# A change to a kernel

A Trainium2 kernel in raw Bass. Each change is traced through the code before it is run; then its result is given, and at the end why.

## The inputs

From the reference program:

~~~python
D_MODEL = 1024
BATCH = 1
SEQ = 512
DEPTH = 2
CHUNK = 64
Q_BLOCK = 128
HEAD_DIM = 64
N_HEADS_DIFF = 4
DIFF_V_DIM = 2 * HEAD_DIM
N_HEADS_SB = 8
N_HEADS_FOX = 8
W_DIFF = N_HEADS_DIFF * DIFF_V_DIM
W_SB = N_HEADS_SB * HEAD_DIM
W_FOX = N_HEADS_FOX * HEAD_DIM
D_MIX = W_DIFF + W_SB + W_FOX
ROT_DIM = HEAD_DIM // 4
ROPE_THETA = 500000.0
NORM_EPS = 1e-6
IN_SPLITS = [W_DIFF, W_DIFF, W_DIFF, W_DIFF,
             W_SB, W_SB, W_SB, W_SB,
             W_FOX, W_FOX, W_FOX, W_FOX,
             N_HEADS_FOX]
D_IN = sum(IN_SPLITS)
GRID_W = 64
CTX_LEN = 256
N_MIXERS = 4
EPS = 1e-6
NEG_INF = -1e30
F32 = jnp.float32
HY_ORDER = 2
HY_SHORT = 3
HY_EMB = 33
HY_FFN = 64
HY_FAST_DECAY = 0.3
HY_SLOW_DECAY = 1.5
HY_TARGET = 1e-2
HY_SHIFT = 0.05
SW_HQ = 16
SW_HKV = 4
SW_REP = SW_HQ // SW_HKV
SW_HD = 64
SW_WINDOW = 128
SW_BLOCK = SW_WINDOW
ROPE_BASE = 10000.0
GD_H = 8
GD_DK = 128
GD_DV = 128
GD_QK = GD_H * GD_DK
GD_V = GD_H * GD_DV
GD_CONV = 3
GD_CHUNK = 64
def setup_inputs(seed=0):
    out = dict(first_inputs(seed))
    for name, value in second_inputs(seed + 1).items():
        if name != "x":
            out[name + "_2"] = value
    return out
def setup_inputs(seed=0):
    import zlib
    import numpy as np
    out = dict(_drawn_inputs(seed))
    spreads = {}
    factors = {'diff_subln': 3.566,
     'ctx_2': 4.753,
     'ada_b_2': 3.944,
     'norm1_w_2': 8.0,
     'norm2_w_2': 39.707,
     'final_norm_w_2': 8.675,
     'hy_b_in_2': 7.938,
     'hy_short_b_2': 7.566,
     'hy_ffn_b1_2': 5.915,
     'hy_ffn_b2_2': 4.331,
     'hy_sin_freq_2': 8.0,
     'hy_b_out_2': 64.0,
     'sw_sink_2': 8.0}
    for name, (base, spread) in spreads.items():
        noise = np.random.default_rng([zlib.crc32(name.encode()), seed]).standard_normal(out[name].shape)
        drawn = base * np.exp(spread * noise) if base else spread * noise
        out[name] = jnp.asarray(drawn.astype(out[name].dtype))
    for name, factor in factors.items():
        out[name] = (out[name] * factor).astype(out[name].dtype)
    return out
~~~

## The kernel

This version passes the check below. Parts that the changes do not touch are left out, as marked.

~~~python
from contextlib import ExitStack
import math
import numpy as np
import concourse.bass as bass
from concourse import mybir
F32 = mybir.dt.float32
BF16 = mybir.dt.bfloat16
U32 = mybir.dt.uint32
ALU = mybir.AluOpType
ACT = mybir.ActivationFunctionType
AX_X = mybir.AxisListType.X
P = 128
# ... lines 13 to 16 left out
DEPTH = 2
# ... lines 18 to 20 left out
N_EXP = 16
# ... lines 22 to 31 left out
    at = 0
# ... lines 33 to 90 left out
    def __init__(self, at=0):
        self.at = at
# ... lines 93 to 108 left out
        self.last = None
# ... lines 110 to 113 left out
        self.last = (self.sems[sem], self.counts[sem])
# ... lines 115 to 123 left out
    A.counts = {}
    A.last = None
# ... lines 126 to 141 left out
def build(nc, a, out):
    with ExitStack() as ctx:
# ... lines 144 to 163 left out
        ID_, ON_, GV_, LV_, LS_, MOD_ = (total.take(P), total.take(P), total.take(N_GV), total.take(N_LV),
                                         total.take(DEPTH * N_LV), total.take(2 * 96))
# ... lines 166 to 201 left out
        def mod(layer, which, k, side):
            at = MOD_ + layer * 96 + (which * KD + k) * 2 + side
# ... lines 204 to 211 left out
        class Stream:
            def __init__(self, e):
                self.e, self.n = e, 0
            def load(self, src):
# ... lines 216 to 218 left out
                if self.n in (DEPTH * N_HYB + 4, DEPTH * N_HYB + 5):
                    self.e.wait_ge(S["mod_used"], DEPTH * MOD_SLOTS)
# ... lines 221 to 241 left out
        MOD_SLOTS = 24
        MOD_FIRST = 20
        H_PHASES = 3
        HY_SLOTS = [12 + 4 * (T // P // 2), 12 + 4 * (TC // P // 2) + 2 * 4]
        PHASES_TO_SWA = 1 + DEPTH * H_PHASES + 4 + 2
        SLOT_OPEN = {s: PHASES_TO_SWA + (1 if s == WSLOTS else 2 if s < WSLOTS + 7 else 3) for s in range(WSLOTS, WSLOTS + XSLOTS)}
        BEFORE_FIRST = DEPTH * N_HYB + sum(HY_SLOTS)
        FIRST_RING = [(BEFORE_FIRST + i) % WSLOTS for i in range(WSLOTS)] + list(range(WSLOTS + 2, WSLOTS + 7)) + [LATE, WSLOTS + 1]
        FIRST_OPEN = PHASES_TO_SWA - 2
        PLACE = [n % 4 for n in range(DEPTH * N_HYB)] + [n % WSLOTS for n in range(DEPTH * N_HYB, BEFORE_FIRST)]
# ... lines 252 to 257 left out
        for s_ in range(WSLOTS, WSLOTS + XSLOTS + 1):
            first_open = FIRST_OPEN + (1 if s_ in (LATE, WSLOTS + 1) else 0)
            for begin, phase_ in ((BEFORE_FIRST, first_open), (BEFORE_LAST, SLOT_OPEN.get(s_))):
                here = [n for n in range(begin, begin + 12 * N_EXP) if PLACE[n] == s_]
                if here:
                    OPENED[here[0]] = phase_
        LANDED, FREED, seen = [], [], {}
        for n, s_ in enumerate(PLACE):
# ... lines 266 to 270 left out
        def sp_load_x(e):
            for i, sem in enumerate(X_IN):
                e.dma_start(XT[:, 2 * i:2 * i + 2, :], a["x"][:, 2 * i:2 * i + 2, :]).then_inc(S[sem], 16)
        def act_setup(A):
            e = A.e
            loads = [(v(ID_, P), a["k_ident"]), (v(GV_, N_GV), a["k_gvec"]), (v(LS_, DEPTH * N_LV), a["k_lvec"])]
# ... lines 277 to 280 left out
            for i, sem in enumerate(X_IN):
# ... lines 282 to 285 left out
        def dve_setup(A):
# ... lines 287 to 290 left out
            for i, sem in enumerate(X_IN):
# ... lines 292 to 308 left out
        def act_norm(A, src, sq, rs, n, bank, turn, loads=(), summed=False):
# ... lines 310 to 323 left out
        def pe_sums(bank, x, start, stop, at=0):
# ... lines 325 to 330 left out
        def pe_spread(A, rs, n, banks, at=0):
            rows = P // (n // P)
            for g, bank in enumerate(banks):
# ... lines 334 to 336 left out
        def spread(banks, at=0):
# ... lines 338 to 340 left out
        def pe_norm(A, sq, rs, n, bank, turn, banks=None):
# ... lines 342 to 377 left out
        SEVEN = [4 * c + t for c in (1, 3, 4, 5, 7, 8, 9, 11) for t in (0, 2)]
        SEVEN_V = [4 * c for c in (2, 6, 10)]
        BLOCKS = sorted(SEVEN + SEVEN_V)
        HWHO = ["seven" if j // 2 * 2 in SEVEN or j // 4 * 4 in SEVEN_V else "dve" if (w == "v" or t % 2) else "act" for j, (_, w, t) in enumerate(HK)]
# ... lines 382 to 393 left out
        for l in range(DEPTH):
            units = []
            for j in range(len(HK)):
                units += products_of(j) if j in BLOCKS else [(j, 0, 0)] if HWHO[l][j] != "seven" else []
            bank_of = {unit: n % 7 for n, unit in enumerate(units[2 * l:])}
# ... lines 399 to 401 left out
            SAME_BANK.append({unit: [x for x in units[:n] if bank_of[x] == bank_of[unit]][-1:] for n, unit in enumerate(units)})
        ALL_PRODUCTS = [unit for j in BLOCKS for unit in products_of(j)]
        PRODUCT_NO = {unit: n + 1 for n, unit in enumerate(ALL_PRODUCTS)}
        COPIED_NO = {unit: n + 1 for n, unit in enumerate(x for x in ALL_PRODUCTS if x[1] == 0)}
        READ_NO = {unit: n + 1 for n, unit in enumerate(x for x in ALL_PRODUCTS if x[1])}
# ... lines 407 to 410 left out
        def bank_taken(l, unit):
            for x in SAME_BANK[l][unit]:
                if x[0] not in BLOCKS:
                    return [hyb_written(l, x[0])]
                return [(S["product_read"], READ_NO[x]) if x[1] else (S["copied"], COPIED_NO[x])]
            return []
        def seven(l, unit):
            return ps[:, UNIT_BANK[l][unit], 0:256]
        def wide_quarter(s, i, j):
            return Wc[s][:, 4 * j:4 * j + 4, 256 * i:256 * i + 256]
        def quarter(s, t, i, j):
            return Wc[s][:, 4 * j:4 * j + 4, (t + i) * P:(t + i + 1) * P]
        def right(i, j):
            return HTL[:, 4 * i:4 * i + 4, 256 * j:256 * j + 256]
        def left(pair, i):
            return LEFT[(4 * pair + i) % 6]
        def pool_hyb_proj(A, l):
            gp = nc.gpsimd.tensor_tensor
            def made(out, x, y, op, sem):
                if A.last:
                    A.e.wait_ge(*A.last)
                gp(out, x, y, op).then_inc(A.mark(sem), 1)
            A.last, A.counts = None, {}
            A.e.wait_ge(S["h_ready"], KD)
            made(RIGHT[0], right(0, 1), right(0, 0), ALU.subtract, "data_folded")
            made(RIGHT[1], right(1, 1), RIGHT[0], ALU.subtract, "data_folded")
            made(RIGHT[2], right(1, 1), right(0, 1), ALU.subtract, "data_folded")
            made(RIGHT[3], right(1, 0), RIGHT[1], ALU.subtract, "data_folded")
            free = [0] * 6
            for j in BLOCKS:
                n, t = l * N_HYB + j // 4 * 2, j % 4
                for half in range(2):
                    A.e.wait_ge(S[f"w_in{PLACE[n + half]}"], LANDED[n + half])
                s = PLACE[n]
                if j in SEVEN_V:
                    x, places = [WIDE_LEFT[i] for i in (1, 2, 0, 2)], ((2, 3), (4, 5), (0, 1), (4, 5))
                    w = lambda i, k: wide_quarter(s, i, k)
                else:
                    pair = SEVEN.index(j)
                    x, places = [left(pair, i) for i in range(4)], [((4 * pair + i) % 6,) for i in range(4)]
                    w = lambda i, k: quarter(s, t, i, k)
                SUMS = ((w(1, 0), w(1, 1), ALU.add, 2), (x[0], w(0, 0), ALU.subtract, 1),
                        (w(0, 0), w(1, 0), ALU.subtract, 3), (w(0, 1), x[1], ALU.subtract, 5))
                for i, (one, two, op, product) in enumerate(SUMS):
                    until = max(free[place] for place in places[i])
                    if until:
                        A.e.wait_ge(S["product"], until)
                    made(x[i], one, two, op, "filter_folded")
                    for place in places[i]:
                        free[place] = PRODUCT_NO[j, product, 1 if j in SEVEN_V else 0]
        def pe_seven(A, l, j, s):
            first = 4 * BLOCKS.index(j)
            if j in SEVEN_V:
                SL = [WIDE_LEFT[i] for i in (1, 2, 0, 2)]
                w = lambda i, k: wide_quarter(s, i, k)
            else:
                SL = [left(SEVEN.index(j), i) for i in range(4)]
                w = lambda i, k: quarter(s, j % 4, i, k)
            PRODUCTS = ((w(0, 0), right(0, 0), 0), (SL[1], RIGHT[1], 2), (SL[0], RIGHT[0], 0), (SL[2], RIGHT[2], 3),
                        (w(0, 1), right(1, 0), 0), (SL[3], right(1, 1), 4), (w(1, 1), RIGHT[3], 0))
            for unit in products_of(j):
                _, i, u = unit
                x, y, folded = PRODUCTS[i]
                for sem, count in bank_taken(l, unit):
                    A.e.wait_ge(sem, count)
                if folded and u == 0:
                    A.e.wait_ge(S["filter_folded"], first + folded)
                if j == BLOCKS[0] and i == 1:
                    A.e.wait_ge(S["data_folded"], 4)
                for k in range(4):
                    if j in SEVEN_V:
                        m = mm(seven(l, unit), y[:, k, u * P:(u + 1) * P], x[:, k, :], start=(k == 0), stop=(k == 3))
                    else:
                        m = mm(seven(l, unit), x[:, k, :], y[:, k, :], start=(k == 0), stop=(k == 3))
                    if unit == (j, 0, 0) and j % 4 == 0 and k == 0:
                        m.then_inc(S["w_used"], 2)
                m.then_inc(A.mark("product"), 1)
        def corners(j, u):
            if j in SEVEN_V:
                tiles = hyb_dest(j + u), hyb_dest(j + 2 + u)
                return [[tile[:, 256 * i:256 * i + 256] for tile in tiles] for i in range(2)]
            return [[hyb_dest(j + i)[:, 256 * k:256 * k + 256] for k in range(2)] for i in range(2)]
        def act_seven(A, l, j):
            for unit in products_of(j):
# ... lines 495 to 500 stand in the diff
                for x in (hyb_dest(j), hyb_dest(j + 1)):
                    act(x, x, fn, scale=scale).then_inc(A.mark(), 1)
        def dve_seven(A, l, j):
            def add(out, unit, x, sem="product_read"):
                A.e.wait_ge(S["product"], PRODUCT_NO[unit])
                tt(out, seven(l, unit), x, ALU.add).then_inc(A.mark(sem), 1)
            for unit in products_of(j):
                _, i, u = unit
                C = corners(j, u)
                if i == 1:
                    A.e.wait_ge(S["copied"], COPIED_NO[j, 0, u])
                    add(C[1][0], unit, C[0][0])
                if i == 2:
                    if u == 0:
                        A.e.wait_ge(S["product_read"], READ_NO[j, 1, 1 if j in SEVEN_V else 0])
                    add(C[0][1], unit, C[1][0])
                if i == 3:
                    if u == 0:
                        A.e.wait_ge(S["product_read"], READ_NO[j, 2, 1 if j in SEVEN_V else 0])
                    add(C[1][1], unit, C[0][1], None)
                    add(C[1][0], unit, C[1][0])
                if i == 4:
                    add(C[0][0], unit, C[0][0])
                if i == 5:
                    add(C[0][1], unit, C[0][1])
                if i == 6:
                    if u == 0:
                        A.e.wait_ge(S["product_read"], READ_NO[j, 5, 1 if j in SEVEN_V else 0])
                    add(C[1][0], unit, C[1][0])
                if j in SEVEN_V:
                    if u == 1 and i in (2, 3, 4):
                        yield
                elif i == 3:
                    yield
        def hyb_dest(j):
            kind, w, t = HK[j]
            return {"q": QT, "k": KT, "g": GT, "v": VN}[w][:, kind * 4 + t, :]
        NORM_BANKS = ((3, 4, 5, 6), (1, 2, 3, 4))
        def pe_hyb_proj(A, st, l):
            if l:
                s = st.get()
                for k in range(KD):
                    m = mm(ps[:, EARLY_BANKS[1], :], Wc[s][:, k, P:2 * P], EARLY[:, k, :], start=(k == 0), stop=(k == KD - 1))
                    if k == 2:
                        A.e.wait_ge(S["inverted"], 1)
                        pe_spread(A, RS, T, NORM_BANKS[1])
                m.then_inc(A.mark("psum_full"), 1)
            else:
                A.e.wait_ge(S["inverted"], 1)
                pe_spread(A, RS, T, NORM_BANKS[0])
            for j in range(2 * l, len(HK)):
                if j % 4 == 0:
                    s = st.get()
                if HWHO[l][j] == "seven":
                    if j in BLOCKS:
                        pe_seven(A, l, j, s)
                    if j == 28:
                        pe_lambda(A)
                    if j % 4 == 3 and j < len(HK) - 1:
                        st.next()
                    continue
                for sem, count in bank_taken(l, (j, 0, 0)):
                    A.e.wait_ge(sem, count)
                if l and j == 3:
                    A.e.wait_ge(S["dve_out"], 2)
                kind, w, t = HK[j]
                bank = hyb_bank(l, j)
                for k in range(KD):
                    if j == 2 * l:
                        A.e.wait_ge(S["h_ready"], k + 1)
                    m = mm(ps[:, bank, :], Wc[s][:, k, t * P:(t + 1) * P], HTL[:, k, :], start=(k == 0), stop=(k == KD - 1))
                    if k == 0 and j % 4 == 0 and j:
                        m.then_inc(S["w_used"], 2)
                m.then_inc(A.mark("psum_full"), 1)
                if j == 3:
                    A.e.wait_ge(S["const2_in"], 16)
                    for k in range(KD):
                        r = 32 * (k % 4)
                        m = mm(ps[r:r + 8, 7, :], WFF[:, k, :], HTL[:, k, :], start=(k < 4), stop=(k >= 4))
                    m.then_inc(A.mark("f_ready"), 1)
                if j % 4 == 3 and j < len(HK) - 1:
                    st.next()
            st.done(A)
            end_phase(A)
        def pe_lambda(A):
# ... lines 586 to 592 stand in the diff
            if products[l] is None:
                A.e.wait_ge(S["m_ready"], 1)
            if b % 2 == 0 and z == 0:
                A.e.wait_ge(S[f"mod_in{slot % 2}"], 16 * (slot // 2 + 1))
            w = Wm[slot % 2][:, b % 2, :]
            again = (layer, b, z + 1) in MOD_OPS
            if again and products[l]:
                A.e.wait_ge(*products[l])
            stt(PRODUCT if again else w, w, 1.0, C_ROWS[:, z, :], ALU.mult, ALU.mult, accum_out=mod(layer, b // KD, b % KD, z))\
                .then_inc(S["mod_used"] if b % 2 and not again else A.mark(), 1)
            if again:
                products[l] = A.last
        def dve_mod_bias(A):
            A.e.wait_ge(S["mod_used"], DEPTH * MOD_SLOTS)
            for layer in range(DEPTH):
                at = LS_ + layer * N_LV + LAYER_COLS["ada_b"][0]
                for z, n in ((0, 48), (1, 48 if layer == 0 else 16)):
                    x = v(MOD_ + layer * 96, 48, 2)[:, 0:n, z]
                    tt(x, x, M[:, at:at + n], ALU.add).then_inc(A.mark(), 1)
        SQ = v(QT_, KD, 512)
        RS = v(TMP_, 512)
        def act_hyb_proj(A, l):
            e = A.e
            act_root(A, RS[:, 0:P], ps[:, 7, 0:P], D)
            wff = a["w_ff"][bass.ds(l, 1)].rearrange("o p n -> (o p) n")
            e.dma_start(v(WFF_, KD * 8), wff).then_inc(S["const2_in"], 16)
            for dst, src in ((v(CT_, 1024), a["k_rope"]), (v(TMP_ + 512, 512), a["k_masks"])):
                e.dma_start(dst, src).then_inc(S["const_in"], 16)
            e.dma_start(v(VN_ + 8 * 512, WCH), a["c_rows"]).then_inc(S["i_ready"], 16)
            for j in range(len(HK)):
                if j == 2:
                    A.e.wait_ge(S["i_ready"], 16)
                    act(v(VN_ + 8 * 512, WCH), v(VN_ + 8 * 512, WCH), ACT.Silu).then_inc(A.mark("m_ready"), 1)
                if j in BLOCKS:
                    act_seven(A, l, j)
                elif HWHO[l][j] == "act":
                    A.e.wait_ge(S["psum_full"], hyb_full(l, j))
                    fn = {"g": ACT.Silu}.get(HK[j][1], ACT.Copy)
                    act(hyb_dest(j), ps[:, hyb_bank(l, j), :], fn, scale=0.125 if HK[j][1] == "q" else 1.0)\
# ... lines 632 to 637 stand in the diff
                if j == 11:
                    FT = SMALLROW
                    A.e.wait_ge(S["b_ready"], 1)
                    act(FT[1], FT[1], ACT.Exp, scale=-1.0).then_inc(A.mark(), 1)
                    A.e.wait_ge(*A.last)
                    act(FT[1], FT[1], ACT.Ln, bias=MISC[0:8, 1:2]).then_inc(A.mark("c_ready"), 1)
            A.e.wait_ge(S["const_in"], 32)
            end_phase(A)
        def dve_forget_arguments(A):
            FT = SMALLROW
            A.e.wait_ge(S["f_ready"], 1)
            ts(FT[0], ps[0:8, 7, :], lv("f_bias", p=8), None, ALU.add).then_inc(A.mark(), 1)
            A.e.wait_ge(*A.last)
            for r in (32, 64, 96):
                tt(FT[0], ps[r:r + 8, 7, :], FT[0], ALU.add).then_inc(A.mark(), 1)
                A.e.wait_ge(*A.last)
            ts(FT[1], FT[0], -1.0, None, ALU.mult).then_inc(A.mark(), 1)
            A.e.wait_ge(*A.last)
            tt(FT[1], FT[1], FT[0], ALU.max).then_inc(A.mark("b_ready"), 1)
            ts(FT[0], FT[0], 0.0, None, ALU.min).then_inc(A.mark(), 1)
            A.e.wait_ge(*A.last)
        def dve_forget_sums(A):
            FT = SMALLROW
            A.e.wait_ge(S["c_ready"], 1)
            tt(FT[0], FT[0], FT[1], ALU.subtract).then_inc(A.mark(), 1)
            nc.vector.memset(M[:, BIAS_:BIAS_ + 256], 0.0).then_inc(A.mark(), 1)
            tt(HOT, IDENT[:, 0:8], IDENT[:, 32:40], ALU.add).then_inc(A.mark(), 1)
            A.e.wait_ge(*A.last)
            tt(HOT, HOT, IDENT[:, 64:72], ALU.add).then_inc(A.mark(), 1)
            nc.vector.tensor_tensor_scan(FT[1], one_col[0:8].to_broadcast([8, 512]), FT[0], 0.0, ALU.mult, ALU.subtract).then_inc(A.mark(), 1)
            A.e.wait_ge(*A.last)
            nc.vector.tensor_copy(HOTS, HOT.unsqueeze(2).to_broadcast([P, 8, P])).then_inc(A.mark(), 1)
            nc.vector.tensor_copy(BIAS[0:8], FT[1]).then_inc(A.mark(), 1)
            A.e.wait_ge(*A.last)
            tt(FT[0], FT[1], BIAS[0:8], ALU.subtract).then_inc(A.mark(), 1)
            A.e.wait_ge(*A.last)
            nc.vector.tensor_copy(TB, FT[0]).then_inc(A.mark(), 1)
            A.e.wait_ge(*A.last)
            tt(FT[0], FT[0], TB, ALU.subtract).then_inc(A.mark(), 1)
            nc.vector.tensor_copy(BIAS[32:40], TB).then_inc(A.mark(), 1)
            A.e.wait_ge(*A.last)
            nc.vector.tensor_copy(BIAS[64:72], FT[0]).then_inc(A.mark(), 1)
        SMALLROW = [v(TMP_, 512, p=8), v(TMP_ + 512, 512, p=8)]
        def dve_hyb_proj(A, l):
            LSV = v(LS_, DEPTH, N_LV)
            nc.vector.tensor_copy(v(LV_, N_LV), LSV[:, bass.ds(l, 1), :].rearrange("p o n -> p (o n)")).then_inc(A.mark(), 1)
            dve_invert(A, RS, 1)
            A.e.wait_ge(S["spread"], 1)
            for k in range(KD):
                stt(blocks(HTL[:, k, :]), blocks(XT[:, k, :]), lv("g_pre", k), spread(NORM_BANKS[l]), ALU.mult, ALU.mult).then_inc(A.mark("h_ready"), 1)
            A.e.wait_ge(S["const_in"], 32)
            nc.vector.tensor_copy(half_words(MASK_, 4 * P), v(TMP_ + 512, 512)).then_inc(A.mark(), 1)
            tt(SMALL[:, 0:1], lv("lam_vec", 0), lv("lam_vec", 1), ALU.mult).then_inc(A.mark(), 1)
            tt(SMALL[:, 1:2], lv("lam_vec", 2), lv("lam_vec", 3), ALU.mult).then_inc(A.mark(), 1)
            tt(SMALL[:, 8:9], lv("subln"), lv("one_minus"), ALU.mult).then_inc(A.mark(), 1)
            for j in range(len(HK)):
                if j in BLOCKS:
                    steps = dve_seven(A, l, j)
                    next(steps)
                elif HWHO[l][j] == "seven":
                    next(steps, None)
                elif HWHO[l][j] == "dve":
                    out = ps[:, hyb_bank(l, j), :]
                    if hyb_full(l, j):
                        A.e.wait_ge(S["psum_full"], hyb_full(l, j))
                    if j < 2 * l:
                        if j == 0:
                            nc.vector.tensor_copy(blocks(ROOTS), spread(NORM_BANKS[l])).then_inc(A.mark(), 1)
                            A.e.wait_ge(*A.last)
                        ins = stt(hyb_dest(j), out, 0.125, ROOTS, ALU.mult, ALU.mult)
                    elif HK[j][1] == "q":
                        ins = ts(hyb_dest(j), out, 0.125, None, ALU.mult)
                    else:
                        ins = nc.vector.tensor_copy(hyb_dest(j), out)
                    ins.then_inc(A.mark("dve_out"), 1)
                if j == 7:
# ... lines 714 to 722 stand in the diff
                        dve_mod_bias(A)
                    dve_forget_sums(A)
            A.e.wait_ge(S["a_ready"], 1)
            tt(SMALL[:, 4:5], SMALL[:, 3:4], SMALL[:, 2:3], ALU.subtract).then_inc(A.mark(), 1)
            A.e.wait_ge(*A.last)
            tt(SMALL[:, 5:6], SMALL[:, 4:5], lv("lam_init"), ALU.subtract).then_inc(A.mark(), 1)
            end_phase(A)
        def rope_tile(r):
            return (QT, KT)[r // 4][:, r % 4, :]
        def half_swaps(dst, src):
            return [(dst[r:r + 32], src[r ^ 32:(r ^ 32) + 32]) for r in (0, 32, 64, 96)]
        def act_rope(A, l, r):
            if r:
                A.e.wait_ge(S["g_ready"], r)
            A.e.wait_ge(*hyb_written(l, r))
            for n, (dst, src) in enumerate(half_swaps(RT, rope_tile(r))):
                act(dst, src, ACT.Copy).then_inc(A.mark("e_ready" if n == 3 else None), 1)
        def dve_rope(A, r):
            x = rope_tile(r)
            A.e.wait_ge(S["e_ready"], r + 1)
            tt(RT, RT, ROPE[:, 1, :], ALU.mult).then_inc(A.mark(), 1)
            tt(x, x, ROPE[:, 0, :], ALU.mult).then_inc(A.mark(), 1)
            A.e.wait_ge(*A.last)
            tt(x, x, RT, ALU.add).then_inc(A.mark("g_ready"), 1)
        RT = v(GT_ + 11 * 512, 512)
        HEADS = [(kind, pair) for kind in range(3) for pair in range(4)]
        UN = [(kind, pair, i) for kind, pair in HEADS for i in range(NQ)]
        LAG = 3
        def weights_t(hh):
            if HEADS[hh][0] == 0:
                return v(HT_ + hh % 2 * 2048, 1, 2048)
            if hh % 2 == 0:
                return v(HT_, 2, 2048)
            return v(KT_, (VN_ - KT_) // 2048 + 1, 2048)[:, ::(VN_ - KT_) // 2048, :]
        def pe_attn(A):
            for s in range(len(UN) + LAG):
                if s < len(UN):
                    kind, pair, i = UN[s]
                    if s >= 2:
                        A.e.wait_ge(S["probs"], s - 1)
                    kw = (i + 1) * P
                    b0 = 2 * (s % 2)
                    tile = 4 * kind + pair
                    for c in range(2):
                        r = 64 * c
                        mm(ps[:, b0 + c, 0:kw], QT[r:r + 64, tile, i * P:kw], KT[r:r + 64, tile, 0:kw], start=True, stop=False)
                    if kind == 2:
                        for c in range(2):
                            mm(ps[:, b0 + c, 0:kw], HOTS[0:72, 2 * pair + c, :], BIAS[0:72, 0:kw], start=False, stop=False)
                    for c in range(2):
                        m = mm(ps[:, b0 + c, i * P:kw], IDB, MASK[:, kind, :], start=False, stop=True)
                    m.then_inc(A.mark("scores"), 1)
                if s >= LAG:
                    u = s - LAG
                    kind, pair, i = UN[u]
                    done = u - 1 if kind == 0 else u
                    if done > 0:
                        A.e.wait_ge(S["turned_out"], done)
                    A.e.wait_ge(S["weights"], u + 1)
                    lo = 512 - (i + 1) * P if kind == 1 else 0
                    for c in range(1 if kind == 0 else 2):
                        bank = 4 + (u % 2 if kind == 0 else c)
                        for j in range(i + 1):
                            m = tr(ps[:, bank, j * P:(j + 1) * P], P_SETS[u % 4][:, c, lo + j * P:lo + (j + 1) * P], IDENT)
                    m.then_inc(A.mark("turned"), 1)
                    if i == 0 and u > 0:
                        pe_pv(A, u // NQ - 1)
            pe_pv(A, len(HEADS) - 1)
            end_phase(A)
        def pe_pv(A, hh):
            kind, pair = HEADS[hh]
            A.e.wait_ge(S["turned_out"], NQ * (hh + 1))
            if hh >= 2:
                A.e.wait_ge(S["o_out"], hh - 1)
            wt = weights_t(hh)
            wide = P if kind == 0 else 64
            for j in range(NQ):
                for c in range(P // wide):
                    col = pair * P + c * wide
                    m = mm(ps[c * wide:(c + 1) * wide, 6 + hh % 2, j * P:T], VN[:, kind * 4 + j, col:col + wide],
# ... lines 803 to 891 left out
        def pe_hyb_out(A, st, l):
            slot = [st.get(), st.get(2)]
            early = [(n, b) for half in (4, 0) for n in range(2) for b in range(half, half + 4)]
            for n, b in early + [(2, b) for b in range(KD)]:
# ... lines 896 to 898 left out
                if (n, b) == (2, 0):
                    st.next(4)
                    slot.append(st.get())
                for k in range(4):
                    m = mm(ps[:, b, :], Wr[slot[n]][:, k, b * P:(b + 1) * P], GT[:, 4 * c + k, :],
# ... lines 904 to 925 left out
            if l + 1 < DEPTH:
                s = st.get()
            for k in range(KD):
                A.e.wait_ge(S["squares"], 4 + KD + k + 1)
                m = pe_sums(7, SQ[:, k, :], k == 0, k == KD - 1)
                if l + 1 < DEPTH:
# ... lines 932 to 948 left out
        def act_hyb_out(A, l):
            if l == DEPTH - 1:
# ... lines 951 to 962 left out
            for k in range(KD):
                A.e.wait_ge(S["b_ready"], k + 1)
                act(SQ[:, k, :], XT[:, k, :], ACT.Square).then_inc(A.mark("squares"), 1)
                if l + 1 < DEPTH:
                    gain = LS_ + (l + 1) * N_LV + LAYER_COLS["g_pre"][0] + k
                    act(EARLY[:, k, :], XT[:, k, :], ACT.Copy, scale=M[:, gain:gain + 1]).then_inc(A.mark("f_ready"), 1)
            if l == DEPTH - 1:
# ... lines 970 to 996 left out
        def act_mod_norm(A, n, sq, rs, layer, which, turn, bank=7, loads=(), summed=False):
            L, X, H = side(n)
            act_norm(A, X, sq, rs, L, bank, turn, loads, summed)
            for k in range(KD):
                A.e.wait_ge(S["scaled"], (turn - 1) * KD + k + 1)
                act(H[:, k, :], H[:, k, :], ACT.Identity, bias=mod(layer, which, k, n)).then_inc(A.mark("h_ready"), 1)
        def dve_mod_norm(A, n, sq, rs, layer, which, norm, turn, banks, summed=False):
            L, X, H = side(n)
            sc = v(MOD_ + layer * 96, 48, 2)[:, (which + 1) * KD:(which + 2) * KD, n]
# ... lines 1006 to 1008 left out
            stt(g, sc, 1.0, gv(norm, layer * KD, KD), ALU.add, ALU.mult).then_inc(A.mark(), 1)
# ... lines 1010 to 1054 left out
        def window_slot(e, y, n, j):
            at = DEPTH * N_HYB + sum(HY_SLOTS[:y.n]) + 12 + n * y.ne + j
            e.wait_ge(S[f"w_in{PLACE[at]}"], LANDED[at])
            return v(SLOT_AT[PLACE[at]], 4, 512)
        def load_filter_out(e, sem, n, at=0):
# ... lines 1060 to 1064 left out
        def pe_filter(A, y, j, m, bank, at=0):
# ... lines 1066 to 1071 left out
        def dve_filter(A, y, n, j, done, bank, biased=None):
# ... lines 1073 to 1167 left out
        def dve_hy_a(A, y):
            L = y.L
            dve_mod_norm(A, y.n, v(KS_, KD, L), v(y.Q_, L), 0, 0, "norm1", 1, y.norm_banks, summed=not y.n)
            if y.n:
                for z, out_bias in enumerate((OUT_BIAS, OUT_BIAS_C)):
# ... lines 1173 to 1383 left out
        CX_AT = DEPTH * N_HYB + HY_SLOTS[0] + 12
# ... lines 1385 to 1609 left out
        SEL_, HNC_, KEPT_, IO_ = em.take(2 * 1280), em.take(2 * 1024), em.take(1024), em.take(T)
# ... lines 1611 to 1615 left out
        assert DEPTH * N_LV >= 48
# ... lines 1617 to 1626 left out
        GROUP = 4
        AUX_ENGINE = {"x": "act", "xc": "act", "g": "act", "i": "dve", "y": "dve", "yc": "dve"}
        OUTER_BANKS = (3, 0, 1, 2)
        class Moe:
            def __init__(s, layer):
                s.layer = layer
                s.ctx = layer == 0
# ... lines 1634 to 1671 left out
            def chosen(s, n, t, lo, hi):
                if s.ctx:
                    at, first, last = SEL_ + lo // GROUP % 2 * 1280, lo % GROUP, (hi - 1) % GROUP + 1
                    if n:
                        return v(at + 1024, 2, GROUP * CAP_C)[:, t, first * CAP_C:last * CAP_C]
                    return v(at, 4, GROUP * CAP_L)[:, t, first * CAP_L:last * CAP_L]
                x = v(s.SEL_ + lo // 2 % 2 * 512, 4, 2 * CAP_L)
                return x[:, t, lo % 2 * CAP_L:(hi - 1) % 2 * CAP_L + CAP_L]
            def shift(s, k, n):
                return 0.0 if s.ctx else mod(s.layer, 3, k, n)
# ... lines 1682 to 1685 left out
            def plan(s):
                inner = (2, 3, 6) if s.ctx else (2, 3, 4, 5, 6)
                for i in range(4):
                    s.put("first", OUTER_BANKS, "xc" if s.ctx else "x", 0, i)
                if s.ctx:
                    s.put("first", OUTER_BANKS, "i", 1)
# ... lines 1692 to 1730 left out
        def dve_top(A, m_, n, row, turn, done, after_rounds=None, after_count=None):
# ... lines 1732 to 1789 left out
        def pe_gate_shift(A, m_):
            for z in m_.sides:
                for k in range(KD):
                    m = mm(ps[:, 4, 32 * z:32 * z + 32], mod(m_.layer, 3, k, z).to_broadcast([P, P]), m_.RTR[:, k, :],
# ... lines 1794 to 1815 left out
        def pe_gate_rows(A, z, groups, done):
            H = side(z)[2]
            for i, (t, half) in enumerate(groups):
# ... lines 1819 to 1840 left out
        def act_gate_rows(A, m_, z, groups, done):
            HN = m_.side(z)[3]
            A.e.wait_ge(S["e_ready"], z + 1)
            for i, (t, half) in enumerate(groups):
# ... lines 1845 to 1848 left out
        def dve_gate_gain(A, m_):
            for z in m_.sides:
                scale = v(MOD_ + 96 * m_.layer, 48, 2)[:, 4 * KD:5 * KD, z]
                stt(GAINS[z], scale, 1.0, gv("norm2", m_.layer * KD, KD), ALU.add, ALU.mult).then_inc(A.mark("k_ready"), 1)
# ... lines 1853 to 1986 left out
        def act_first_gate(A, m_):
            e = A.e
            e.dma_start(m_.RTR, a["router"][m_.layer].rearrange("p (k n) -> p k n", n=32)).then_inc(S["const_in"], 16)
# ... lines 1990 to 2170 left out
        def act_second_gate(A, m_):
            H = side(0)[2]
            e = A.e
            e.dma_start(m_.RTR, a["router"][m_.layer].rearrange("p (k n) -> p k n", n=32)).then_inc(S["const_in"], 16)
# ... lines 2175 to 2280 left out
        def dve_aux(A, m_, spot):
            for n in m_.spots.get(spot, ()):
# ... lines 2283 to 2288 left out
                if kind == "y":
                    stt(XT[:, j, :], ps[:, bank, :], mod(m_.layer, 5, j, 0), XT[:, j, :], ALU.mult, ALU.add)\
# ... lines 2291 to 2304 left out
                else:
                    for d in range(2):
                        k = 2 * j + d
                        stt(CT[:, k, :], ps[:, bank, 256 * d:256 * d + 256], mod(m_.layer, 5, k, 1), CT[:, k, :], ALU.mult, ALU.add)\
# ... lines 2309 to 2312 left out
        def pe_moe_d(A, m_, st):
            pe_aux(A, m_, "first")
# ... lines 2315 to 2354 left out
        def pe_moe_both(A, m_, st):
# ... lines 2356 to 2380 left out
            pe_aux(A, m_, "first")
# ... lines 2382 to 2442 left out
        def act_moe_d(A, m_):
# ... lines 2444 to 2459 left out
            act_aux(A, m_, "first")
# ... lines 2461 to 2478 left out
        def dve_moe_d(A, m_):
# ... lines 2480 to 2518 left out
            if m_.ctx:
                select(1)
                dve_aux(A, m_, "first")
# ... lines 2522 to 2570 left out
        def act_sw_a(A):
# ... lines 2572 to 2578 left out
            for j, (w, n, t) in enumerate(SWT):
                if j % 2 == 0:
                    A.e.wait_ge(S["psum_full"], j + 1)
                    for i, (dst, src, sc) in enumerate(sw_dests(j)):
# ... lines 2583 to 2600 left out
        def pe_sw_a(A, st):
            pe_norm(A, SQW(T), v(RT2_, T), T, 7, 1, SW_BANKS[0])
            for j, (w, n, t) in enumerate(SWT):
# ... lines 2604 to 2632 left out
        def dve_sw_a(A):
# ... lines 2634 to 2641 left out
            for j in range(len(SWT)):
                if j % 2:
                    A.e.wait_ge(S["psum_full"], j + 1)
                    for i, (dst, src, sc) in enumerate(sw_dests(j)):
# ... lines 2646 to 2652 left out
        def act_sw_rope(A, r):
# ... lines 2654 to 2657 left out
            for n, (dst, x) in enumerate(half_swaps(SW_SWAP[r % 2], SW_ROPE[r])):
# ... lines 2659 to 2688 left out
        TURN_AT = {x: n for n, x in enumerate(TURNS)}
# ... lines 2690 to 2699 left out
        def pe_sw_c(A):
            for s in range(len(SU) + SLAG):
# ... lines 2702 to 2718 left out
                if s < len(SU):
# ... lines 2720 to 2722 left out
                    masked = [(x, 3 if kb < i else 2) for x, kb in enumerate(window(i)) if kb != i]
# ... lines 2724 to 2792 left out
                        nc.vector.tensor_copy(OS[64 * rp:64 * rp + 64, 2 * g:2 * g + 2, i * P:(i + 1) * P], src[:, :, rp, :])\
                            .then_inc(A.mark("o_out" if h and rp else None), 1)
            for s in range(len(SU) + SLAG):
                if s < len(SU):
                    g, i, rp = SU[s]
                    wd = 640 if wide(s) else 512
                    at = 2 * (s % 4)
                    nm, sink = MISC[:, 32 + at:34 + at], MISC[:, 80 + 4 * g + 2 * rp:82 + 4 * g + 2 * rp]
                    A.e.wait_ge(S["scores"], s + 1)
                    both = score_cols(s, 0, 0, 1536).rearrange("p (c n) -> p c n", c=2)[:, :, 0:wd]
                    nc.vector.tensor_reduce(nm, both, AX_X, ALU.max, negate=True).then_inc(A.mark(), 1)
                    A.e.wait_ge(*A.last)
                    tt(nm, nm, sink, ALU.min).then_inc(A.mark(), 1)
                    A.e.wait_ge(*A.last)
                    tt(MISC[:, 48 + at:50 + at], nm, sink, ALU.subtract).then_inc(A.mark("maxima"), 1)
                if 1 <= s <= len(SU):
                    u = s - 1
                    wd = 640 if wide(u) else 512
                    at = 2 * (u % 4)
                    A.e.wait_ge(S["probs"], u + 1)
                    sm = MISC[:, 40 + at:42 + at]
                    tt(sm, sm, MISC[:, 48 + at:50 + at], ALU.add).then_inc(A.mark(), 1)
                    A.e.wait_ge(*A.last)
                    nc.vector.reciprocal(sm, sm).then_inc(A.mark(), 1)
                    A.e.wait_ge(*A.last)
                    for c in range(2):
                        x = PW[u % 4][:, c, 0:wd]
                        ts(x, x, sm[:, c:c + 1], None, ALU.mult).then_inc(A.mark("weights" if c else None), 1)
                u = s - SLAG
                if u >= 4 and u % 4 == 0:
                    evac_o(u // 4 - 1)
            evac_o(len(SU) // 4 - 1)
            end_phase(A)
        FINAL_SQ, FINAL_RS = v(HN1_, KD, T), v(XS1_, P)
        def pe_final(A):
            for k in range(KD):
                A.e.wait_ge(S["squares"], k + 1)
                m = pe_sums(7, FINAL_SQ[:, k, :], k == 0, k == KD - 1)
            m.then_inc(A.mark("stat"), 1)
            A.e.wait_ge(S["inverted"], 1)
            pe_spread(A, FINAL_RS, T, GATE_SPREAD, P)
        def act_final(A, m_):
            act_load_root(A)
            for k in range(KD):
                A.e.wait_ge(*m_.evacuated(m_.jobs.index(("y", N_EXP // 2 - 1, k))))
                act(FINAL_SQ[:, k, :], XT[:, k, :], ACT.Square).then_inc(A.mark("squares"), 1)
            A.e.wait_ge(S["stat"], 1)
            act_root(A, FINAL_RS, ps[:, 7, 0:P], D)
            for k in range(0, KD, 2):
                A.e.wait_ge(S["scaled"], k + 1)
                A.e.dma_start(out[:, k, :], HTL[:, k, :]).then_inc(S["stored"], 16)
            A.e.wait_ge(S["stored"], 16 * KD)
        def sp_final(e):
            for k in range(1, KD, 2):
                e.wait_ge(S["scaled"], k + 1)
                e.dma_start(out[:, k, :], HTL[:, k, :]).then_inc(S["stored"], 16)
            e.wait_ge(S["stored"], 16 * KD)
        def dve_final(A):
            dve_invert(A, FINAL_RS, 1)
            A.e.wait_ge(S["spread"], 1)
            for k in range(KD):
                stt(blocks(HTL[:, k, :]), blocks(XT[:, k, :]), gv("final", k), spread(GATE_SPREAD, P), ALU.mult, ALU.mult)\
                    .then_inc(A.mark("scaled"), 1)
            A.e.wait_ge(*A.last)
        MOES = [Moe(0), Moe(1)]
        @block.sync
        def _(sp):
            st = Stream(sp)
            sp_load_x(sp)
            def experts(layer):
                for e in range(N_EXP):
                    for c in range(12):
                        st.load(a["moe_w"][layer, e, c])
            for l in range(DEPTH):
                wi, wo = (a[n][bass.ds(l, 1)] for n in ("w_in", "w_out"))
                def project(c):
                    for half in range(2):
                        st.load(wi[:, 2 * c + half].rearrange("o p n -> (o p) n"))
                def modulate(slot):
                    if slot >= 2:
                        sp.wait_ge(S["mod_used"], slot - 1)
                    sp.dma_start(v(SLOT_AT[4 + slot % 2], WCH), a["ada_w_2"][slot // MOD_SLOTS, slot % MOD_SLOTS])\
                        .then_inc(S[f"mod_in{slot % 2}"], 16)
                first, last = ((0, MOD_FIRST), (MOD_FIRST, DEPTH * MOD_SLOTS))[l]
                project(0)
                for c in range(1, 12):
                    project(c)
                    if c <= 8:
                        for slot in range(first + (last - first) * (c - 1) // 8, first + (last - first) * c // 8):
                            modulate(slot)
                for c in range(6):
                    st.load(wo[:, c].rearrange("o p n -> (o p) n"))
            for y in HYENAS:
                for c in range(12):
                    st.load(a["hy_w_in_2"][c])
                for c, _o in UNITS:
                    for j in range(y.ne):
                        st.load(a[f"k_win_{y.tag}"][c * y.ne + j])
                for c in list(range(4)) * (2 * y.n):
                    st.load(a["hy_w_out_2"][c])
            experts(0)
            for c in range(6):
                st.load(a["sw_w_in_2"][c])
            for c in range(4):
                st.load(a["sw_w_out_2"][c])
            experts(1)
            S.phase = PHASES_TO_SWA + 3
            sp_final(sp)
        @block.tensor
        def _(e):
            A = Engine(e, "pe", S)
            st = Stream(e)
            pe_setup(A)
            for l in range(DEPTH):
                pe_hyb_proj(A, st, l)
                pe_attn(A)
                pe_hyb_out(A, st, l)
            pe_hy_a(A, HYENAS[0], st)
            pe_hy_b(A, HYENAS[0], st)
            pe_hy_a(A, HYENAS[1], st)
            pe_ctx_b(A, st)
            pe_first_gate(A, MOES[0], st)
            pe_moe_both(A, MOES[0], st)
            pe_sw_a(A, st)
            pe_sw_c(A)
            pe_second_gate(A, MOES[1], st)
            pe_moe_d(A, MOES[1], st)
            pe_final(A)
        @block.scalar
        def _(e):
            A = Engine(e, "act", S)
            act_setup(A)
            for l in range(DEPTH):
                act_hyb_proj(A, l)
                act_attn(A)
                act_hyb_out(A, l)
            act_hy_a(A, HYENAS[0])
            act_hy_b(A, HYENAS[0])
            act_hy_a(A, HYENAS[1])
            act_ctx_b(A)
            act_first_gate(A, MOES[0])
            act_moe_d(A, MOES[0])
            act_sw_a(A)
            act_sw_c(A)
            act_second_gate(A, MOES[1])
            act_moe_d(A, MOES[1])
            act_final(A, MOES[1])
        @block.vector
        def _(e):
            A = Engine(e, "dve", S)
            dve_setup(A)
            for l in range(DEPTH):
                dve_hyb_proj(A, l)
                dve_attn(A)
                dve_hyb_out(A)
            dve_hy_a(A, HYENAS[0])
            dve_hy_b(A, HYENAS[0])
            dve_hy_a(A, HYENAS[1])
            dve_ctx_b(A)
            dve_first_gate(A, MOES[0])
            dve_moe_d(A, MOES[0])
            dve_sw_a(A)
            dve_sw_c(A)
            dve_second_gate(A, MOES[1])
            dve_moe_d(A, MOES[1])
            dve_final(A)
        @block.gpsimd
        def _(e):
            A = Engine(e, "pool", S)
            for p in range(PHASES_TO_SWA + 3):
                if p in (1, 1 + H_PHASES):
                    pool_hyb_proj(A, p // H_PHASES)
# ... lines 2965 to 2971 left out
def pack_vectors(inp):
# ... lines 2973 to 2980 left out
    for l in range(DEPTH):
# ... lines 2982 to 3017 left out
def expert_slots(gate, up, down, halves_first):
# ... lines 3019 to 3022 left out
    for at, (x, y, cx, cy) in enumerate(pairs):
# ... lines 3024 to 3029 left out
def prepare(inputs):
# ... lines 3031 to 3034 left out
    arrays["w_in"] = np.stack([column_slots(rotated_apart(w_in[l][:, :6144])) for l in range(DEPTH)])
    arrays["w_ff"] = np.ascontiguousarray(w_in[:, :, 6144:].reshape(DEPTH, KD, P, 8).transpose(0, 2, 1, 3).reshape(DEPTH, P, KD * 8))
    arrays["w_out"] = np.stack([row_slots(np.roll(w, -512, axis=0)) for w in f("w_out")])
    arrays["ada_w_2"] = np.ascontiguousarray(
        f("ada_w_2").transpose(0, 2, 1).reshape(DEPTH, 24, 2, P, D).transpose(0, 1, 3, 2, 4).reshape(DEPTH, 24, P, WCH))
# ... lines 3040 to 3042 left out
    arrays["moe_w"] = np.stack([expert_slots(f("moe_w_gate_2")[l], f("moe_w_up_2")[l], f("moe_w_down_2")[l], l == 0)
                                for l in range(DEPTH)])
# ... lines 3045 to 3050 left out
    for n, x in shape_constants().items():
        arrays["k_" + n] = np.ascontiguousarray(x)
    return arrays
def kernel(**inputs):
# ... lines 3055 to 3058 left out
    aps = {n: nc.dram_tensor("in_" + n, x.shape, F32, kind="ExternalInput").ap() for n, x in arrays.items()}
    out = nc.dram_tensor("out_x", (P, KD, T), F32, kind="ExternalOutput").ap()
    build(nc, aps, out)
    r = run_bass_kernel_spmd(nc, [{"in_" + n: x for n, x in arrays.items()}], core_ids=[0])
    o = np.asarray(r.results[0]["out_x"])
    return np.ascontiguousarray(o.transpose(2, 1, 0).reshape(1, T, D))
~~~

## The check

Each version is built for the chip and then run in the instruction-level simulator with its race detector on. The run must end, and the outputs must be finite and agree with the reference within bounds. A version can fail by a data race, a semaphore race, a deadlock, NaN or inf, wrong values, a read of memory that it has not written, or a refusal by the build. The simulator fills memory that was never written with NaN and refuses most reads of bytes that still belong to an earlier tile.

## Change 1, to the kernel above

~~~diff
--- before.py
+++ after.py
@@ -495,6 +495,7 @@
                 if unit[1] == 0:
                     A.e.wait_ge(S["product"], PRODUCT_NO[unit])
                     act(corners(j, unit[2])[0][0], seven(l, unit), ACT.Copy).then_inc(A.mark("copied"), 1)
+        def act_seven_last(A, l, j):
             if HK[j][1] in "gq":
                 fn, scale = {"g": (ACT.Silu, 1.0), "q": (ACT.Copy, 0.125)}[HK[j][1]]
                 A.e.wait_ge(*hyb_written(l, j))
@@ -586,7 +587,6 @@
             A.e.wait_ge(S["b_ready"], 1)
             mm(ps[:, 7, 0:2], ONES, SMALL[:, 0:2], start=True, stop=True).then_inc(A.mark("d_ready"), 1)
         MOD_OPS = [(layer, b, z) for layer in range(DEPTH) for b in range(48) for z in range(2) if z == 0 or layer == 0 or b < 16]
-        MOD_SPLIT = [MOD_FIRST, DEPTH * MOD_SLOTS - MOD_FIRST]
         products = [None] * DEPTH
         def dve_mod_product(A, l, layer, b, z):
             slot = layer * MOD_SLOTS + b // 2
@@ -632,6 +632,8 @@
                         .then_inc(A.mark("act_out"), 1)
                 if j >= 12 and j % 2 == 0 and (j - 12) // 2 < 8:
                     act_rope(A, l, (j - 12) // 2)
+                if j in BLOCKS:
+                    act_seven_last(A, l, j)
                 if j == 35:
                     A.e.wait_ge(S["d_ready"], 1)
                     act(SMALL[:, 2:4], ps[:, 7, 0:2], ACT.Exp).then_inc(A.mark("a_ready"), 1)
@@ -714,9 +716,9 @@
                     dve_forget_arguments(A)
                 if j >= 13 and (j - 13) % 2 == 0 and (j - 13) // 2 < 8:
                     dve_rope(A, (j - 13) // 2)
-                for layer, b, z in MOD_OPS:
-                    at = layer * MOD_SLOTS + b // 2 - l * MOD_FIRST
-                    if 0 <= at < MOD_SPLIT[l] and j == 2 + (2 * at + b % 2) * 33 // (2 * MOD_SPLIT[l]):
+                here = [x for x in MOD_OPS if l == (x[0] * MOD_SLOTS + x[1] // 2 >= MOD_FIRST)]
+                for n, (layer, b, z) in enumerate(here):
+                    if j == 2 + n * 33 // len(here):
                         dve_mod_product(A, l, layer, b, z)
                 if j == 35:
                     if l == DEPTH - 1:
~~~

### Trace

1. The diff by hunks.
 - `act_seven` keeps only its PSUM copies (`copied`). Its tail (the wait on `hyb_written(l, j)` and in-place Silu or scaled copy of tiles j, j+1) becomes `act_seven_last`.
 - `MOD_SPLIT` is deleted.
 - ScalarE calls `act_seven_last` after `act_rope`, within the same j.
 - On VectorE, the j of each `dve_mod_product` comes from its index in `here` instead of from its slot. It touches `mod_in0/1`, `mod_used`, `Wm`, `C_ROWS`, `PRODUCT`.

2. Does the moved tail upset ScalarE? First trip is j=12: copies, `act_rope(0)`, then the tail. `act_rope` waits `g_ready` r and `hyb_written(l, r)`, r up to 7. Its g_ready comes from `dve_rope(r-1)` at VectorE j=11+2r, below the present 12+2r. VectorE's `dve_rope` at j=13 comes after the last steps of block 12, so the tail's wait is no longer in front of anything VectorE needs there. At j=4 and 6 no rope runs and the order is unchanged. The rope uses `RT`, gate tile 11, which block 46 fills long after the last rope at j=26/27. The tail is still before `end_phase`, so attention stays behind it. This closes.

3. Which items fall in `here`? For l=0 the slots below 20: layer 0, b 0..39, two sides, 80 items. For l=1: layer 0 b 40..47 (16 items), layer 1 b 0..15 (32), b 16..47 (32), also 80. `l == (…)` compares 0/1 with a bool, which is legal. Every item gets one j from 2 to 2+79*33//80 = 34, so none is lost and `mod_used` still ends at 48. `MOD_SPLIT` has no other printed reader.

4. Could the products overrun `C_ROWS` at value tiles 8 on? Block 40 overwrites those, and the last product stays at j=34. `bank_taken` holds TensorE to bank reuse, so block 38 needs VectorE's reads of block 36, after j=34. Closed.

5. Pacing is what changed. SyncE runs `project(c)` and then `modulate(slot)` in program order. `modulate` does `sp.wait_ge(S["mod_used"], slot - 1)`, so slot-2 must be finished before the next `project` is even issued. VectorE finishes a slot at some j, having first passed the products of tile j. So the finishing j of the last slot's predecessor-by-two must lie in chunk c or earlier.

6. Layer 0, slot s finishes at n=4s+3. c=2: last slot 4, s=2, n=11, j=6, chunk 1. c=6: last slot 14, s=12, n=51, j=23, chunk 5. c=8: last slot 19, s=17, n=71, j=31, chunk 7. All are within c.

7. Layer 1, slots from 20, 28 of them. c=1 loads 20..22, s=20, n=3, j=3, chunk 0. c=2 loads 23..26, s=24, n=19, j=2+627//80=9, chunk 2. c=3 loads 27..29, s=27, n=31, j=14, chunk 3. c=4 loads slots 20+10 .. 20+14-1 = 30..33.

8. At c=4, `modulate(33)` waits `mod_used` >= 32, meaning slot 31 done. Slot 31 is layer 1, b 14 and 15; its increment is on (1, 15, 1), where `again` is false. That item has n=16+31=47, so j=2+1551//80=2+19=21. Tile 21 is in chunk 5. Under the old formula at=11, b odd: 2+23*33//56=15, chunk 3, which was in time.

9. Can VectorE reach j=21 without chunk 5? At j=20, `j in BLOCKS` holds, so `dve_seven` waits `S["product"]` for `PRODUCT_NO` of block 20. TensorE's `pe_seven` for block 20 follows `st.get()` at j=20, reading chunk 5's weights. Those are loaded by `project(5)`, behind the stuck wait in SyncE's own program. Pool's folding for block 20 also waits `w_in` of the same slots. The circle is SyncE on `mod_used` 32, VectorE on `product`, TensorE on chunk 5, SyncE.

10. Might `mod_used` reach 32 another way? Each odd b without a later side increments once; slots 0..30 give 31. TensorE's marks do not touch it in the printed lines, so nothing else supplies the 32nd.

11. Weighing: the ScalarE reorder looks sound and layer 0 runs through. In layer 1 the circular wait holds on every schedule, since each link is program order or an exact count. The forecast is that the run stops in the second pass of the projection, with no printed sign of an earlier race.

Verdict before the run: it deadlocks (chance of passing: 3 in 100).

### Result

The version deadlocked.

~~~text
DeadlockException: Deadlock detected!
simulate(): machine quiescent with 6 timeline(s) still parked — deadlock:
  Core 0: ACT waits for PE, PE waits for SP, SP waits for DVE, DVE waits for ACT.
  Core 0: ACT is stuck at I-12668 (Activation, kernel.py:497): product_a (Sem188) is 56 and must be >= 57. PE I-3401 (Matmult, kernel.py:484) would add 1, but comes 5 instructions after I-3396, where PE is stuck; 97 more instructions would add to it.
  Core 0: PE is stuck at I-3396 (EventSemaphore, just before kernel.py:484): w_in0 (Sem102) is 160 and must be >= 176. SP I-199 (DMACopy, kernel.py:225) would add 16, but comes 1 instruction after I-197, where SP is stuck; 39 more instructions would add to it.
  Core 0: SP is stuck at I-197 (DMACopy, kernel.py:2876): mod_used (Sem126) is 31 and must be >= 32. DVE I-16166 (TensorScalarPtr, kernel.py:601) would add 1, but comes 18 instructions after I-16138, where DVE is stuck; 16 more instructions would add to it.
  Core 0: DVE is stuck at I-16138 (EventSemaphore, just before kernel.py:507): copied_a (Sem181) is 8 and must be >= 9. ACT I-12668 (Activation, kernel.py:497) would add 1, but ACT is stuck at it; 45 more instructions would add to it.
  Core 0: PL is stuck at I-20226 (EventSemaphore, just before kernel.py:432): w_in0 (Sem102) is 160 and must be >= 176. SP I-199 (DMACopy, kernel.py:225) would add 16, but comes 1 instruction after I-197, where SP is stuck; 39 more instructions would add to it.
~~~

## Trying a fix

Steps 8 and 9 found it: SP stands at `mod_used` 31 of 32, so `w_in0` stays 160 of 176, PE and Pool lack chunk 5, and ACT and DVE hang on `product_a` and `copied_a`. Loads must follow the new product pacing, which the change wanted.

~~~diff
--- before.py
+++ after.py
@@ -588,4 +588,6 @@
             mm(ps[:, 7, 0:2], ONES, SMALL[:, 0:2], start=True, stop=True).then_inc(A.mark("d_ready"), 1)
         MOD_OPS = [(layer, b, z) for layer in range(DEPTH) for b in range(48) for z in range(2) if z == 0 or layer == 0 or b < 16]
+        MOD_PARTS = [[x for x in MOD_OPS if l == (x[0] * MOD_SLOTS + x[1] // 2 >= MOD_FIRST)] for l in range(DEPTH)]
+        MOD_AT = {x: 2 + n * 33 // len(part) for part in MOD_PARTS for n, x in enumerate(part)}
         products = [None] * DEPTH
         def dve_mod_product(A, l, layer, b, z):
@@ -717,7 +719,6 @@
                 if j >= 13 and (j - 13) % 2 == 0 and (j - 13) // 2 < 8:
                     dve_rope(A, (j - 13) // 2)
-                here = [x for x in MOD_OPS if l == (x[0] * MOD_SLOTS + x[1] // 2 >= MOD_FIRST)]
-                for n, (layer, b, z) in enumerate(here):
-                    if j == 2 + n * 33 // len(here):
+                for layer, b, z in MOD_PARTS[l]:
+                    if j == MOD_AT[layer, b, z]:
                         dve_mod_product(A, l, layer, b, z)
                 if j == 35:
@@ -2880,6 +2881,6 @@
                 for c in range(1, 12):
                     project(c)
-                    if c <= 8:
-                        for slot in range(first + (last - first) * (c - 1) // 8, first + (last - first) * c // 8):
+                    for slot in range(first, last):
+                        if c == max(1, MOD_AT[slot // MOD_SLOTS, slot % MOD_SLOTS * 2, 0] // 4):
                             modulate(slot)
                 for c in range(6):
~~~

Each slot now loads after `project` of the chunk where its first product runs. The product that frees its buffer comes earlier in program order, so it needs no later chunk. First products run from j=2 to j=34, so every slot loads once, in chunks 1 to 8, and `mod_used` still reaches 48. The risk is a left-out wait on a following chunk, or a race in the moved ScalarE tail; both look small. Chance of passing: 88 in 100.

The patched version passed the check.

The run confirms that the pacing-based load rule cures the cycle, in the simulator; the patched version was not run on a chip. It adds no wait and keeps both parts of the change. The old issue windows are given up in layer 0 too, which had no fault. "after `project` of the chunk where its first product runs" fails for j=2 and 3: `max(1, ...)` puts those loads after `project(1)`. The waits inside `Stream.load` are partly in left-out lines, so that they close no new cycle rests on the passing run. The hunks were not tested singly.

## Why change 1 failed

Rule, from the code: SyncE runs its waits in program order, so a wait before a weight load must be met by work that needs no later load. Before the change, the product tiles and the issue windows both divided the slots evenly, so the freeing product came in time. The change divides the products evenly instead, and a slot has four products where both sides are used and two where one is, so slot 31 finishes at tile 21, while the load of slot 33 still stood before `project(5)`.

A chip would hang too (not run): the Trainium skill's page on debugging hangs names an unsatisfiable set of semaphore waits as a cause.

The trace in hindsight. The forecast was right. Steps 7 and 8 decided it: slot 33, count 32 and tile 21 recount correctly.

Step 9 has one wrong link: "`dve_seven` waits `S["product"]`". At i=1 it first waits `S["copied"]`; the product wait is inside `add`, after it. So its circle omits ScalarE, which the message includes.

Step 2's gate tile and step 4's value tiles rest on `HK`, and step 2's phase end on `end_phase`, all left out. The patched version passed with the tail still moved and the product tiles unchanged, which settles these doubts for the simulator.

To carry over. When the places of the consumers or the order of the producer queue change, check each slot-reuse wait in the queue: the work that satisfies it must not need a load queued behind that wait.
